# A change to a kernel

A Trainium2 kernel in raw Bass. Each change is traced through the code before it is run; then its result is given, and at the end why.

## The inputs

From the reference program:

~~~python
D_MODEL = 2048
BATCH = 1
SEQ = 256
DEPTH = 2
S5_WIDTH = D_MODEL // 4
S5_GROUP = 16
S5_GROUPS = S5_WIDTH // S5_GROUP
S5_STATE = 64
HEAD_DIM = 64
ATTN_HEADS = 8
ATTN_KV_HEADS = 2
ATTN_WIDTH = ATTN_HEADS * HEAD_DIM
IDX_HEADS = 4
IDX_DIM = 64
TOPK_MAX = 256
Q_BLOCK = 128
SSD_WIDTH = D_MODEL // 2
SSD_HEAD_DIM = 64
SSD_HEADS = SSD_WIDTH // SSD_HEAD_DIM
SSD_GROUPS = 2
SSD_STATE = 128
SSD_CONV = 4
SSD_CHUNK = 128
SSD_XBC = SSD_WIDTH + 2 * SSD_GROUPS * SSD_STATE
MEM_LEN = 256
MEM_HEADS = 4
MEM_WIDTH = MEM_HEADS * HEAD_DIM
N_BRANCH = 4
ROPE_THETA = 500000.0
ROPE_DIM = HEAD_DIM // 4
DEEPNORM_ALPHA = (2 * DEPTH) ** 0.25
DEEPNORM_BETA = (8 * DEPTH) ** -0.25
LN_EPS = 1e-5
RMS_EPS = 1e-5
IN_WIDTH = sum(w for _, w in SPLITS)
kernel_name = "hybrid_s5_dsa_ssd_deepnorm"
~~~

The reference program's inputs, by name, type and shape:

~~~text
x: float32 [1, 256, 2048]
mem: float32 [1, 256, 2048]
positions: int32 [1, 256]
w_in: float32 [2, 2048, 13908]
b_gate: float32 [2, 8192]
s5_lam_re: float32 [2, 32, 64]
s5_lam_im: float32 [2, 32, 64]
s5_log_dt: float32 [2, 32]
s5_b_re: float32 [2, 32, 64, 16]
s5_b_im: float32 [2, 32, 64, 16]
s5_c_re: float32 [2, 32, 16, 64]
s5_c_im: float32 [2, 32, 16, 64]
s5_d: float32 [2, 32, 16]
s5_w_glu: float32 [2, 512, 512]
s5_b_glu: float32 [2, 512]
ssd_conv_w: float32 [2, 4, 1536]
ssd_conv_b: float32 [2, 1536]
ssd_dt_bias: float32 [2, 16]
ssd_a_log: float32 [2, 16]
ssd_d: float32 [2, 16]
ssd_norm_g: float32 [2, 1024]
mem_w_kv: float32 [2, 2048, 512]
w_br_s5: float32 [2, 512, 2048]
w_br_attn: float32 [2, 512, 2048]
w_br_ssd: float32 [2, 1024, 2048]
w_br_mem: float32 [2, 256, 2048]
w_out: float32 [2, 2048, 2048]
ln_g: float32 [2, 2048]
ln_b: float32 [2, 2048]
~~~

## The kernel

This version passes the check below. Parts that the changes do not touch are left out, as marked.

~~~python
import math
from contextlib import ExitStack
import numpy as np
import concourse.bass as bass
from concourse import mybir
F32 = mybir.dt.float32
I32 = mybir.dt.int32
ALU = mybir.AluOpType
ACT = mybir.ActivationFunctionType
AX = mybir.AxisListType
P = 128
D = 2048
SEQ = 256
DEPTH = 2
KT = D // P
MT = SEQ // P
BANK = 512
# ... lines 18 to 21 left out
HD = 64
AH, AKV, IH = 8, 2, 4
TOPK = 64
SSDW, SSDH, SSDN, SSDG = 1024, 16, 128, 2
XBC = SSDW + 2 * SSDG * SSDN
XT = XBC // P
CONV = 4
MEMH = 4
NB = 4
ROPE = 16
# ... lines 32 to 39 left out
GELU_C = math.sqrt(2.0 / math.pi)
# ... lines 41 to 44 left out
KB = (S5W + AH * HD + SSDW + MEMH * HD) // P
SLOT = KB * P
NSLOT = 3
ROPED = AH + AKV + IH + 1
# ... lines 49 to 53 left out
PARAMS = (('lre', PAIRS), ('lim', PAIRS), ('ldt', PAIRS), ('bre', PAIRS * H5), ('bim', PAIRS * H5),
          ('cre', PAIRS * H5), ('cim', PAIRS * H5), ('dsk', PAIRS), ('bglu', S5W // P), ('cw', XT * CONV),
          ('cb', XT), ('dtb', SSDH), ('alog', SSDH), ('dh', SSDH), ('ng', SSDW // P), ('bg', KT * NB))
PW = sum(n for _, n in PARAMS)
# ... lines 58 to 61 left out
    _o += _w
STREAM = ([('u5', i) for i in range(4)] + [('small', 0)] + [('xbc', i) for i in range(XT)]
          + [('tok', i) for i in range(8)] + [('z5', i) for i in range(4)] + [('glu', 0)]
          + [('zssd', i) for i in range(8)] + [('zatt', i) for i in range(4)]
# ... lines 66 to 72 stand in the diff
def build(nc, x, x_t, mem_t, pos, w, par, ln_g, ln_b, out):
    ctx = ExitStack()
    with ctx:
        def sb(name, shape, dt=F32):
            return ctx.enter_context(nc.sbuf_tensor(name, shape, dt))
# ... lines 78 to 82 left out
        xT = sb("xT", [P, KT, SEQ])
        ring = sb("ring", [P, NSLOT, SLOT])
        memT = sb("memT", [P, KT, SEQ])
        merged = memT
        yT = sb("yT", [P, KB, SEQ])
# ... lines 88 to 97 left out
        U = sb("U", [P, PAIRS, C5])
        wide = sb("wide", [P, 2 * D])
        W5 = wide[:, :].rearrange("p (r g n) -> p r g n", r=2, g=PAIRS)
        xs = wide[:, 0:D].rearrange("p (m n) -> p m n", m=MT)
# ... lines 102 to 104 left out
        GD = sb("GD", [P, 2, PAIRS, Q5 + 1, 2 * H5])
        BD = sb("BD", [P, 2, PAIRS, 2 * H5])
# ... lines 107 to 111 left out
        zssd = sflat.rearrange("p (m n) -> p m n", m=MT)
# ... lines 113 to 121 left out
        LG = gflat[:, 0:2 * BANK].rearrange("p (a n) -> p a n", a=2)
# ... lines 123 to 131 left out
        zatt = xflat[:, 0:1024].rearrange("p (f t) -> p f t", f=4)
        qmT = xflat[:, 1024:1536].rearrange("p (f t) -> p f t", f=2)
        kmT = xflat[:, 1536:2048].rearrange("p (f t) -> p f t", f=2)
        zmem = xflat[:, 2048:2560].rearrange("p (f t) -> p f t", f=2)
        vm = xflat[:, 2560:3072].rearrange("p (m n) -> p m n", m=MT)
# ... lines 137 to 139 left out
        Bt = sb("Bt", [P, SSDG, SSDN])
        prev = U[:, :, :].rearrange("p g c -> p (g c)")
        cbT = sb("cbT", [P, MT, SSDG, P])
        seg = sb("seg", [P, 2, BANK])
# ... lines 144 to 148 left out
        tg = sb("tg", [P, 2, NB, SEQ])
# ... lines 150 to 154 left out
        gp = [ctx.enter_context(nc.psum_tensor(f"gp{i}", [P, BANK], F32)) for i in range(4)]
        sp = [ctx.enter_context(nc.psum_tensor(f"sp{i}", [P, BANK], F32)) for i in range(4)]
        slot_full = [sem(f"slot_full{i}") for i in range(NSLOT)]
# ... lines 158 to 175 left out
        def pv(name, rows=P):
            a, b = PO[name]
            return prm[0:rows, a:b]
        def after(eng, s):
            n = [0]
            def link(ins, also=None):
                n[0] += 1
                ins.then_inc(s, 1)
                eng.wait_ge(s, n[0])
            return link
        def signals(eng, step):
            count = {}
            def tell(ins, s):
                count[s.num] = count.get(s.num, 0) + 1
                ins.then_inc(s, 1)
                eng.wait_ge(s, count[s.num])
# ... lines 192 to 204 left out
        with nc.Block() as block:
            @block.sync
            def _(s):
                s.dma_start(posi[:], pos).then_inc(c_in, 16)
                s.dma_start(xT[:], x_t).then_inc(x_in, 16)
# ... lines 210 to 213 left out
            def _(g):
# ... lines 215 to 232 left out
            def _(v):
# ... lines 234 to 247 left out
            def _(a):
# ... lines 249 to 254 left out
        JOBS = ([('u5', i, 1) for i in range(4)] + [('small', 0, 2)] + [('xbc', i, 1) for i in range(XT)]
# ... lines 256 to 258 left out
                + [('zmem', i, 1) for i in range(2)] + [('vmem', 0, 2)])
        START = {}
        nbank = 0
        for name, i, b in JOBS:
            START[name, i] = nbank
            nbank += b
        NPROJ = nbank
        LAST = {('small', 0): AT['small', 0], ('tok', 0): AT['tok', 3], ('tok', 1): AT['tok', 7],
                ('zssd', 0): AT['zssd', 3], ('zssd', 1): AT['zssd', 7], ('vmem', 0): AT['vmem', 1]}
# ... lines 268 to 273 stand in the diff
            return P if sparse and qb == 0 else SEQ
        def steps(c):
            return slice(CONV - 1 + c * P, CONV - 1 + (c + 1) * P)
        dt, da, acs, eacs, dec = (dts[:, i] for i in range(5))
        xdd = mg[:, :, :].rearrange("p a n -> p (a n)")
        with nc.Fori(0, DEPTH) as layer:
            with nc.Block() as block:
                @block.sync
                def _(s):
                    s.dma_start(prm[:], par[bass.ds(layer, 1)].rearrange("a p n -> p (a n)")).then_inc(par_in, 16)
                    for n, (kind, i) in enumerate(STREAM):
                        if n >= NSLOT:
                            s.wait_ge(units_done, n - NSLOT + 1)
                        wd = WIDTH.get(kind, UNIT)
                        src = w[kind][bass.ds(layer, 1), i].rearrange("a p n -> p (a n)")
# ... lines 289 to 295 stand in the diff
                            s.dma_start(lng, ln_g[bass.ds(layer, 1)].to_broadcast([P, D])).then_inc(lng_in, 16)
                            s.dma_start(lnb, ln_b[bass.ds(layer, 1)].to_broadcast([P, D])).then_inc(lnb_in, 16)
                    for m in range(MT):
                        s.wait_ge(ln_done, m + 1)
# ... lines 300 to 302 left out
                def _(g):
# ... lines 304 to 321 left out
                def _(t):
                    def unit(kind, i=0):
                        n = AT[kind, i]
                        t.wait_ge(slot_full[n % NSLOT], 16 * (n // NSLOT + 1))
                        return ring[:, n % NSLOT, :]
                    def bank_free(n):
                        if n >= 4:
                            t.wait_ge(taken, n - 3)
                    def proj_t(kind, i, moving=xT):
                        b = START[kind, i]
                        wt = unit(kind, i)
                        bank_free(b)
                        for k in range(KT):
# ... lines 335 to 341 stand in the diff
                        for j in range(n):
                            wt = unit(kind, i * n + j)
                            for m in range(MT):
                                for k in range(per):
                                    kk = j * per + k
# ... lines 347 to 352 stand in the diff
                        mm.then_inc(done, 1)
                    for i in range(4):
                        proj_t('u5', i)
                    proj_m('small', 0, 1, SMALL)
# ... lines 357 to 363 left out
                    for q in range(4):
                        t.wait_ge(w5_out, 5 + q)
                        for j in range(4):
                            gi = 4 * q + j
                            for r in range(2):
                                mm = t.matmul(sp[q][0:32, j * P:(j + 1) * P], BD[:, r, gi, :],
                                              GD[:, r, gi, 0:Q5, :].rearrange("p j h -> p (j h)"),
                                              start=r == 0, stop=r == 1)
                        mm.then_inc(k5_ps, 1)
                    for i in range(0, 6):
                        proj_t('xbc', i)
                    t.wait_ge(taken, 4)
                    t.wait_ge(k5_out, 4)
                    for q in range(4):
                        r, half = q % 2, q // 2
                        for j in range(8):
                            gi = 8 * half + j
                            mm = t.matmul(sp[q][:, j * C5:(j + 1) * C5], W5[:, r, gi, :], U[:, gi, :],
                                          start=True, stop=True)
                        mm.then_inc(in5_ps, 1)
# ... lines 384 to 392 left out
                    for c in range(MT):
                        for g in range(SSDG):
                            n = c * SSDG + g
                            mm = t.matmul(sp[1][:, n * P:(n + 1) * P], xb[:, 8 + g, steps(c)],
                                          xb[:, 10 + g, steps(c)], start=True, stop=True)
                    mm.then_inc(cb_ps, 1)
                    for n in range(5):
                        if n >= 2:
                            t.wait_ge(xs_out, n - 1)
# ... lines 402 to 407 left out
                    t.wait_ge(xs_out, 5)
                    for half in range(2):
                        for j in range(8):
# ... lines 411 to 413 left out
                            for r in range(2):
                                mm = t.matmul(o, GD[:, r, gi, 1:Q5 + 1, :].rearrange("p j h -> p (j h)"),
                                              ST[:, 0:C5, r, gi], start=False, stop=r == 1)
                        mm.then_inc(y5_ps, 1)
# ... lines 418 to 428 left out
                    wt = unit('glu')
                    t.wait_ge(y5_out, 2)
                    for j in range(4):
                        for k in range(4):
                            mm = t.matmul(sp[2 + j // 2][:, (j % 2) * SEQ:(j % 2 + 1) * SEQ],
                                          wt[:, k * BANK + j * P:k * BANK + (j + 1) * P], y5[:, k, :],
                                          start=k == 0, stop=k == 3)
                    mm.then_inc(units_done, 1)
                    t.wait_ge(qk_out, 4)
                    for qb in range(MT):
                        nk = (qb + 1) * P
                        if qb:
                            t.wait_ge(ix_out, 1)
                        for h in range(IH):
                            r = slice(HD * (h % 2), HD * (h % 2 + 1))
                            mm = t.matmul(sp[h % 2][:, (h // 2) * SEQ:(h // 2) * SEQ + nk],
# ... lines 445 to 527 stand in the diff
                        tiles = keys_of(b) // P
                        for n, (f, half) in enumerate(heads):
                            for s in range(tiles):
                                v = (tok[:, s, C_V + half * HD:C_V + (half + 1) * HD] if sparse else
                                     vm[:, s, (2 * f + half) * HD:(2 * f + half + 1) * HD])
                                blk = n * tiles + s
                                o = n % (len(heads) // 2)
# ... lines 535 to 542 stand in the diff
                            wt = unit('gate', NB * d + b)
                            if b == 0 and d >= 2:
                                t.wait_ge(gate_t, NB * (d - 1))
                            for k in range(KT):
# ... lines 547 to 560 stand in the diff
                        for j in range(4):
                            wt = unit('out', 4 * c + j)
                            for m in range(MT):
                                if j == 0 and c >= 2:
                                    t.wait_ge(res_done, 2 * (c - 2) + m + 1)
                                for k in range(4):
                                    kk = 4 * j + k
                                    mm = t.matmul(gp[2 * (c % 2) + m][:], merged[:, kk, m * P:(m + 1) * P],
                                                  wt[:, k * BANK:(k + 1) * BANK], start=kk == 0, stop=kk == KT - 1)
                            mm.then_inc(units_done, 1)
                    for n in range(8):
                        m, q = n // 4, n % 4
                        t.wait_ge(ln_done, m + 1)
                        if n >= 4:
                            t.wait_ge(xt_out, n - 3)
                        four(sp[q], [xtok[:, m, f * P:(f + 1) * P] for f in range(4 * q, 4 * q + 4)], xt_ps)
                @block.scalar
                def _(a):
                    def done(kind, i=0):
                        a.wait_ge(units_done, LAST.get((kind, i), AT[kind, 0] + i) + 1)
                        return START[kind, i]
                    def copy(o, i, **k):
                        return a.activation(o, i, ACT.Copy, **k)
                    a.wait_ge(par_in, 16)
                    a.activation(s5s[:, 0], pv('ldt'), ACT.Exp).then_inc(disc_act, 1)
                    a.wait_ge(disc_arg, 1)
                    a.activation(s5s[:, 1], s5s[:, 1], ACT.Exp)
                    a.activation(dts[:, 5, 0], pv('alog'), ACT.Exp).then_inc(a_step, 1)
                    a.activation(s5s[:, 3:5], s5s[:, 3:5], ACT.Sin).then_inc(disc_act, 1)
                    for i in range(4):
                        b = done('u5', i)
                        for pr in range(4):
                            src = gp[b % 4][32 * pr:32 * pr + 32, 0:SEQ].rearrange("p (c q) -> p q c", q=Q5)
                            for q in range(Q5):
                                ins = copy(U[32 * q:32 * q + 32, 4 * i + pr, :], src[:, q, :])
                        ins.then_inc(taken, 1)
                    b = done('small')
                    for m in range(MT):
                        copy(tok[:, m, 2 * BANK:TOKW], gp[(b + m) % 4][:, 0:SMALL]).then_inc(taken, 1)
                    a.wait_ge(dt_arg, 1)
                    a.activation(dts[:, 6], dts[:, 6], ACT.Exp).then_inc(dt_exp, 1)
# ... lines 602 to 605 left out
                    for q in range(4):
                        a.wait_ge(k5_ps, q + 1)
                        copy(K5[:, q * BANK:(q + 1) * BANK], sp[q][0:32, :]).then_inc(k5_out, 1)
# ... lines 609 to 612 left out
                    for s in range(Q5):
                        ins = copy(T5[32 * s:32 * s + 32, :, 32 * s:P], k5v[:, :, 0:P - 32 * s])
                    ins.then_inc(t5_out, 1)
                    def xbc_evac(i):
                        b = done('xbc', i)
                        copy(xb[:, i, CONV - 1:], gp[b % 4][:, 0:SEQ]).then_inc(taken, 1)
# ... lines 619 to 628 left out
                    for q in range(4):
                        r, half = q % 2, q // 2
# ... lines 631 to 637 left out
                    for i in range(2):
                        b = done('tok', i)
                        for m in range(MT):
                            copy(tok[:, m, i * BANK:(i + 1) * BANK], gp[(b + m) % 4][:]).then_inc(taken, 1)
# ... lines 642 to 644 left out
                    a.activation(dec[:, 0], dec[:, 0], ACT.Exp).then_inc(acs_exp, 1)
                    for n in range(5):
                        a.wait_ge(xs_ps, n + 1)
                        bank = sp[2 + n % 2]
                        (copy(xs[:, n // 2, (n % 2) * BANK:(n % 2 + 1) * BANK], bank[:]) if n < 4 else
                         copy(Bt[:].rearrange("p g n -> p (g n)"), bank[:, 0:SSDG * P])).then_inc(xs_out, 1)
                    def z_evac(bank, cols, dst, th_dst):
                        copy(dst, bank[:, 0:cols])
                        a.activation(th_dst, bank[:, 0:cols], ACT.Tanh, scale=0.5).then_inc(taken, 1)
# ... lines 654 to 656 left out
                    for n in range(4):
                        a.wait_ge(qk_ps, n + 1)
                        m, h = n // 2, n % 2
                        copy(qkT[:, 4 * h:4 * h + 4, m * P:(m + 1) * P],
                             sp[n % 2][:].rearrange("p (f t) -> p f t", f=4)).then_inc(qk_out, 1)
                    a.wait_ge(gelu_arg, 1)
                    a.activation(LG.rearrange("p a n -> p (a n)"), LG.rearrange("p a n -> p (a n)"), ACT.Tanh,
                                 scale=GELU_C).then_inc(gelu_t, 1)
                    a.wait_ge(units_done, AT['glu', 0] + 1)
                    a.wait_ge(half_done, 1)
                    for j in range(4):
# ... lines 668 to 732 stand in the diff
                        copy(xT[:, 4 * q:4 * q + 4, m * P:(m + 1) * P],
                             sp[q][:].rearrange("p (f t) -> p f t", f=4)).then_inc(xt_out, 1)
                    a.wait_ge(xt_out, 8)
                @block.vector
                def _(v):
                    link, tell = signals(v, v_step)
                    tt, ts, stt = v.tensor_tensor, v.tensor_scalar, v.scalar_tensor_tensor
                    v.wait_ge(par_in, 16)
                    lre, lim = pv('lre'), pv('lim')
# ... lines 742 to 832 left out
                    v.wait_ge(taken, b + 2)
# ... lines 834 to 855 left out
                    def conv(i):
                        v.wait_ge(taken, START['xbc', i] + 1)
# ... lines 858 to 875 left out
                    v.wait_ge(taken, START['tok', 1] + 2)
# ... lines 877 to 901 left out
                    v.wait_ge(xs_out, 4)
# ... lines 903 to 912 left out
                    for hf in range(2):
                        v.wait_ge(y5_ps, hf + 1)
                        for j in range(8):
                            gi = 8 * hf + j
                            dst = y5[32 * (gi % 4):32 * (gi % 4) + 32, gi // 4, :].rearrange("p (c q) -> p q c", q=Q5)
                            for q in range(Q5):
                                ins = v.tensor_copy(dst[:, q, :], sp[2 + hf][32 * q:32 * q + 32, j * C5:(j + 1) * C5])
# ... lines 920 to 928 left out
                    v.wait_ge(taken, START['z5', 3] + 1)
# ... lines 930 to 932 left out
                    for qb in range(MT):
                        nk = (qb + 1) * P
                        sc, sm = sco[:, 0:nk], stm[:, 0:nk]
                        v.wait_ge(ix_ps, qb + 1)
                        for h in range(IH):
                            ps = sp[h % 2][:, (h // 2) * SEQ:(h // 2) * SEQ + nk]
                            ins = ts(sm if h else sc, ps, 0.0, wi[:, qb, h:h + 1], ALU.max, ALU.mult)
                            if h == IH - 1:
                                tell(ins, ix_out)
                                v.wait_ge(ix_out, qb + 1)
# ... lines 943 to 946 left out
                        vis = seen[:, SEQ - nk:SEQ]
# ... lines 948 to 950 left out
                            link(v.match_replace(sc, top[:], sc, TAKEN))
                        link(ts(sc, sc, TAKEN / 1.5, MASKED, ALU.is_gt, ALU.mult))
                        link(tt(amask[:, qb, 0:nk], sc, vis, ALU.add))
                    v.wait_ge(glu_t, 4)
# ... lines 955 to 963 stand in the diff
                        if n >= 2:
                            v.wait_ge(yd_ps, n - 1)
                        v.wait_ge(ab_ps, n + 1)
                        link(tt(sg, sp[0][:].rearrange("p (h l) -> p h l", h=4),
                                acs[:, c, 4 * rd:4 * rd + 4].unsqueeze(2).to_broadcast([P, 4, P]), ALU.subtract))
                        tell(tt(sg, sg, maskT[:].unsqueeze(1).to_broadcast([P, 4, P]), ALU.add), seg_done)
                    def seg_mul(n):
                        c, rd = n // 4, n % 4
                        sg = seg[:, n % 2].rearrange("p (h l) -> p h l", h=4)
                        v.wait_ge(seg_exp, n + 1)
                        tell(tt(sg, sg, cbT[:, c, rd // 2].unsqueeze(1).to_broadcast([P, 4, P]), ALU.mult), m_done)
                    def y_in(c):
                        v.wait_ge(yd_ps, 4 * (c + 1))
                        for b in range(2):
                            d = xs[:, c, b * BANK:(b + 1) * BANK]
                            tell(tt(d, d, sp[2 + b][:], ALU.add), yd_out)
                    for n in range(8):
                        seg_arg(n)
                        if n:
# ... lines 983 to 988 stand in the diff
                        tell(tt(tmp, sp[1][:].rearrange("p (h e) -> p h e", e=HD),
                           eacs[:, 1, 8 * g:8 * g + 8].unsqueeze(2).to_broadcast([P, 8, HD]),
                           ALU.mult), yo_out)
# ... lines 992 to 999 stand in the diff
                    link(stt(xsf, xsf, 0.5, zsf, ALU.mult, ALU.mult))
                    for m in range(MT):
                        for g in range(SSDG):
                            y = xs[:, m, g * BANK:(g + 1) * BANK]
                            link(stt(cv.rearrange("p a n -> p (a n)"), y, 1.0, y, ALU.mult, ALU.mult,
                                     accum_out=rms[:, 0, m, g:g + 1]))
                    tell(ts(rms[:, 0], rms[:, 0], 1.0 / BANK, RMS_EPS, ALU.mult, ALU.add), rms_arg)
                    v.wait_ge(rms_pow, 1)
                    for m in range(MT):
                        for g in range(SSDG):
# ... lines 1010 to 1022 stand in the diff
                        v.wait_ge(lg_ps, b + 1)
                        if b >= 2:
# ... lines 1025 to 1031 stand in the diff
                                         amask[:, qb, 0:nk].unsqueeze(1).to_broadcast([P, nh // 2, nk]),
                                         ALU.mult, ALU.add))
                            else:
                                link(ts(lh, ps, ATT_SCALE, None, ALU.mult))
                        tell(v.tensor_reduce(smx[:, 0, b % 2, 0:nh], lg, AX.X, ALU.max, negate=True), lg_out)
                    def normed(b):
                        nk, nh = keys_of(b), len(BATCH[b][2])
                        v.wait_ge(lg_exp, b + 1)
                        link(v.reciprocal(smx[:, 2, b % 2, 0:nh], smx[:, 1, b % 2, 0:nh]))
                        lg = LG[:, b % 2].rearrange("p (h k) -> p h k", h=nh)
                        tell(tt(lg, lg, smx[:, 2, b % 2, 0:nh].unsqueeze(2).to_broadcast([P, nh, nk]),
                           ALU.mult), p_done)
                    def gated(b):
                        sparse, qb, heads = BATCH[b]
                        v.wait_ge(o_ps, b + 1)
                        f, n = heads[0][0], len(heads) // 2
                        z = (zatt if sparse else zmem)[:, f:f + n, qb * P:(qb + 1) * P]
# ... lines 1049 to 1061 stand in the diff
                        v.wait_ge(units_done, AT['branch', d] + 1)
                        v.wait_ge(gate_t, NB * (d + 1))
                        for i in range(2):
                            link(stt(mg[:, i], tg[:, d % 2, 2 * i:2 * i + 2].rearrange("p b n -> p (b n)"), 1.0,
                                     sp[pair + i][:], ALU.add, ALU.mult))
                        link(tt(mg[:, 0], mg[:, 0], mg[:, 1], ALU.add))
                        tell(tt(merged[:, d, :], mg[:, 0, 0:SEQ], mg[:, 0, SEQ:], ALU.add), mg_done)
                        v.wait_ge(mg_done, d + 1)
                    v.wait_ge(ax_done, 1)
                    for c in range(4):
                        v.wait_ge(units_done, AT['out', 4 * c + 3] + 1)
                        for m in range(MT):
                            n = MT * c + m
                            xv = xtok[:, m, c * BANK:(c + 1) * BANK]
                            tell(stt(xv, gp[2 * (c % 2) + m][:], 0.5, xv, ALU.mult, ALU.add), res_done)
                            v.wait_ge(res_done, n + 1)
                            link(v.bn_stats(st6[:, m, c, :], xv))
                    v.wait_ge(lng_in, 16)
                    v.wait_ge(lnb_in, 16)
                    gf, bf = lng, lnb
                    for m in range(MT):
                        link(v.bn_aggr(mv[:, m, 0:2], st6[:, m].rearrange("p c s -> p (c s)")))
                        tell(ts(mv[:, m, 2:3], mv[:, m, 1:2], LN_EPS, None, ALU.add), var_done)
# ... lines 1085 to 1091 left out
def kernel(**inputs):
# ... lines 1093 to 1126 left out
    def state(m):
        rest = m.shape[3:]
        m = m.reshape((DEPTH, PAIRS, 2, P5) + rest)
        return np.moveaxis(m, 1, 3).reshape(DEPTH, P, -1)
# ... lines 1131 to 1164 left out
~~~

## The check

Each version is built for the chip and then run in the instruction-level simulator with its race detector on. The run must end, and the outputs must be finite and agree with the reference within bounds. A version can fail by a data race, a semaphore race, a deadlock, NaN or inf, wrong values, a read of memory that it has not written, or a refusal by the build. The simulator fills memory that was never written with NaN and refuses most reads of bytes that still belong to an earlier tile. The race detector takes semaphore waits and drains, with what follows from them, as order. Queue order serves between TensorE's matmuls and transposes, except in the row-tile case below; on another engine it does not order a compute instruction's write after an earlier compute instruction's read, whatever the distance. It also counts as data races, when nothing orders them, two engines on one PSUM bank and 32-partition quadrant, reads included; two matmuls from different row tiles of one tiling mode into one bank and quadrant; and two Pool instructions in which different Q7 cores both read or both write the same 16 partitions, the cores being counted from each operand's start partition. A wait on an engine's compute instruction covers its earlier compute instructions. Most reads of SBUF or PSUM bytes last written under another tensor's name are refused, padding included.

## Change 1, to the kernel above

~~~diff
--- before.py
+++ after.py
@@ -66,7 +66,9 @@
           + [('qmem', i) for i in range(2)] + [('kmem', i) for i in range(2)] + [('zmem', i) for i in range(2)]
           + [('vmem', i) for i in range(2)])
 for _d in range(KT):
-    STREAM += [('gate', NB * _d + _b) for _b in range(NB)] + [('branch', _d)]
+    STREAM += [('gate', NB * _d + _b) for _b in range(NB)]
+    if _d:
+        STREAM += [('branch', 0), ('branch', 1)] if _d == 1 else [('branch', _d)]
 STREAM += [('out', i) for i in range(16)]
 AT = {u: n for n, u in enumerate(STREAM)}
 WIDTH = {'small': KT * SMALL, 'branch': SLOT}
@@ -268,6 +270,7 @@
         BATCH = ([(True, 0, [(2 * j, 0), (2 * j + 1, 0), (2 * j, 1), (2 * j + 1, 1)]) for j in range(2)]
                  + [(True, 1, [(j, 0), (j, 1)]) for j in range(4)]
                  + [(False, qb, [(j, 0), (j, 1)]) for qb in range(MT) for j in range(2)])
+        NSPARSE = sum(sparse for sparse, _, _ in BATCH)
         KOF = [(0, 4), (4, 8), (8, 16), (16, 18)]
         def keys_of(b):
             sparse, qb, _ = BATCH[b]
@@ -289,7 +292,7 @@
                         s.dma_start(ring[:, n % NSLOT, 0:wd], src).then_inc(slot_full[n % NSLOT], 16)
                         if n == 3:
                             s.dma_start(memT[:], mem_t).then_inc(mem_in, 16)
-                        if n == AT['gate', NSLOT + 1]:
+                        if n == AT['gate', NSLOT + 2 * NB]:
                             s.wait_ge(ys_ps, 4)
                             s.dma_start(xtok, out.rearrange("(m p) n -> p m n", p=P)).then_inc(x_in, 16)
                             s.wait_ge(o_ps, len(BATCH))
@@ -335,7 +338,7 @@
                             mm = t.matmul(gp[b % 4][:, 0:SEQ], wt[:, k * P:(k + 1) * P], moving[:, k, :],
                                           start=k == 0, stop=k == KT - 1)
                         mm.then_inc(units_done, 1)
-                    def proj_m(kind, i, n, cols, src=xT):
+                    def proj_m(kind, i, n, cols, src=xT, then=lambda j: None):
                         b = START[kind, i]
                         per = KT // n
                         bank_free(b + 1)
@@ -347,6 +350,7 @@
                                     mm = t.matmul(gp[(b + m) % 4][:, 0:cols], src[:, kk, m * P:(m + 1) * P],
                                                   wt[:, k * cols:(k + 1) * cols], start=kk == 0, stop=kk == KT - 1)
                             mm.then_inc(units_done, 1)
+                            then(j)
                     def four(out_bank, tiles, done):
                         for j, tile in enumerate(tiles):
                             mm = t.transpose(out_bank[:, j * P:(j + 1) * P], tile, ident[:])
@@ -445,83 +449,69 @@
                                           qkT[r, 5 + h // 2, qb * P:(qb + 1) * P], qkT[r, 7, 0:nk],
                                           start=True, stop=True)
                         mm.then_inc(ix_ps, 1)
-                    for i in range(2):
-                        proj_m('zssd', i, 4, BANK)
-                    t.wait_ge(xdt_done, 1)
-                    t.wait_ge(xs_out, 5)
-                    t.wait_ge(glu_t, 4)
-                    for g in range(SSDG):
-                        t.matmul(sp[2 + g][:], Bt[:, g, :], xdd[:, g * BANK:(g + 1) * BANK], start=True,
-                                 stop=True).then_inc(st_ps, 1)
-                    t.wait_ge(ix_out, 2)
                     def diag(n):
                         c, rd = n // 4, n % 4
                         t.wait_ge(m_done, n + 1)
+                        if n == 4:
+                            t.wait_ge(yd_out, 2)
                         for j in range(4):
                             h = 4 * rd + j
                             mm = t.matmul(sp[2 + h // 8][:, (h % 8) * HD:(h % 8 + 1) * HD],
                                           seg[:, n % 2, j * P:(j + 1) * P], xdt[:, c, h * HD:(h + 1) * HD],
                                           start=True, stop=True)
                         mm.then_inc(yd_ps, 1)
-                    t.wait_ge(st_out, 2)
-                    for n in range(8):
+                    def ssd_round(n):
                         if n:
                             t.wait_ge(seg_done, n)
+                        else:
+                            t.wait_ge(ix_out, 2)
+                            t.wait_ge(st_out, 2)
                         for j in range(4):
                             h = 4 * (n % 4) + j
                             mm = t.matmul(sp[0][:, j * P:(j + 1) * P], da[:, n // 4, h:h + 1].to_broadcast([P, P]),
                                           tri[:], start=True, stop=True)
                         mm.then_inc(ab_ps, 1)
-                        if n == 5:
-                            t.wait_ge(yd_out, 2)
                         if n:
                             diag(n - 1)
-                    for g in range(SSDG):
+                    def carried(g):
                         if g:
                             t.wait_ge(yo_out, 1)
                         t.matmul(sp[1][:], xb[:, 10 + g, steps(1)], prev[:, g * BANK:(g + 1) * BANK],
                                  start=True, stop=True).then_inc(yo_ps, 1)
+                    def state():
+                        t.wait_ge(xdt_done, 1)
+                        t.wait_ge(xs_out, 5)
+                        t.wait_ge(glu_t, 4)
+                        for g in range(SSDG):
+                            t.matmul(sp[2 + g][:], Bt[:, g, :], xdd[:, g * BANK:(g + 1) * BANK], start=True,
+                                     stop=True).then_inc(st_ps, 1)
+                    proj_m('zssd', 0, 4, BANK, then=lambda j: state() if j == 0 else ssd_round(j - 2) if j > 1 else None)
+                    proj_m('zssd', 1, 4, BANK, then=lambda j: ssd_round(j + 2))
+                    proj_t('zatt', 0)
+                    ssd_round(6)
+                    proj_t('zatt', 1)
+                    ssd_round(7)
+                    proj_t('zatt', 2)
+                    carried(0)
                     diag(7)
-                    for i in range(4):
-                        proj_t('zatt', i)
+                    proj_t('zatt', 3)
+                    carried(1)
                     for i in range(2):
                         proj_t('qmem', i)
-                    t.wait_ge(mem_in, 16)
-                    for i in range(2):
-                        proj_t('kmem', i, memT)
-                    for i in range(2):
-                        proj_t('zmem', i)
-                    proj_m('vmem', 0, 2, MEMH * HD, memT)
-                    t.wait_ge(yd_out, 4)
-                    for n in range(4):
-                        t.wait_ge(ys_done, n // 2 + 1)
-                        if n >= 2:
-                            t.wait_ge(ys_out, n - 1)
-                        h = 4 * (n % 2)
-                        four(sp[2 + n % 2], [xs[:, n // 2, (h + j) * P:(h + j + 1) * P] for j in range(4)], ys_ps)
-                    t.wait_ge(ys_out, 4)
-                    t.wait_ge(yo_out, 2)
-                    t.wait_ge(taken, NPROJ)
                     def logits(b):
                         sparse, qb, heads = BATCH[b]
                         nk = keys_of(b)
-                        if b >= 2:
-                            t.wait_ge(lg_out, b - 1)
+                        if b:
+                            t.wait_ge(lg_out, b)
                         for n, (f, half) in enumerate(heads):
                             r = slice(HD * half, HD * (half + 1))
                             q = (qkT if sparse else qmT)[r, f, qb * P:(qb + 1) * P]
                             k = qkT[r, 4, 0:nk] if sparse else kmT[r, f, 0:nk]
                             c = (n % (len(heads) // 2)) * nk
-                            mm = t.matmul(gp[2 * (b % 2) + half][:, c:c + nk], q, k, start=True, stop=True)
+                            mm = t.matmul(sp[half][:, c:c + nk], q, k, start=True, stop=True)
                         mm.then_inc(lg_ps, 1)
-                    logits(0)
-                    for b, (sparse, qb, heads) in enumerate(BATCH):
-                        if b + 1 < len(BATCH):
-                            logits(b + 1)
-                        t.wait_ge(p_done, b + 1)
-                        if b:
-                            t.wait_ge(pt_out, b)
-                        four(sp[2], [LG[:, b % 2, j * P:(j + 1) * P] for j in range(4)], pt_ps)
+                    def weighted(b):
+                        sparse, qb, heads = BATCH[b]
                         t.wait_ge(pt_out, b + 1)
                         if b:
                             t.wait_ge(o_out, b)
@@ -535,8 +525,50 @@
                                 mm = t.matmul(sp[3][HD * half:HD * (half + 1), o * P:(o + 1) * P], v,
                                               pT[:, b % 2, blk * P:(blk + 1) * P], start=s == 0, stop=s == tiles - 1)
                         mm.then_inc(o_ps, 1)
-                    t.wait_ge(s5_done, 1)
-                    t.wait_ge(o_out, len(BATCH))
+                    def attend(b):
+                        if b < len(BATCH):
+                            t.wait_ge(p_done, b + 1)
+                            if b:
+                                t.wait_ge(pt_out, b)
+                            four(sp[2], [LG[:, b % 2, j * P:(j + 1) * P] for j in range(4)], pt_ps)
+                        if b:
+                            weighted(b - 1)
+                        if b + 1 < len(BATCH):
+                            if b == NSPARSE - 1:
+                                t.wait_ge(taken, START['kmem', 1] + 1)
+                            elif b == NSPARSE:
+                                t.wait_ge(taken, NPROJ)
+                            logits(b + 1)
+                    def ys_turn(m):
+                        t.wait_ge(ys_done, m + 1)
+                        for q in range(2):
+                            if m:
+                                t.wait_ge(ys_out, q + 1)
+                            four(sp[2 + q], [xs[:, m, (4 * q + j) * P:(4 * q + j + 1) * P] for j in range(4)], ys_ps)
+                    t.wait_ge(yo_out, 2)
+                    logits(0)
+                    proj_t('kmem', 0, memT)
+                    t.wait_ge(yd_out, 4)
+                    attend(0)
+                    proj_t('kmem', 1, memT)
+                    attend(1)
+                    for i in range(2):
+                        proj_t('zmem', i)
+                        attend(2 + i)
+                    proj_m('vmem', 0, 2, MEMH * HD, memT, then=lambda j: attend(4 + j))
+                    def branch(d):
+                        pair = 2 * (d % 2)
+                        wt = unit('branch', d)
+                        if d >= 2:
+                            t.wait_ge(mg_done, d - 1)
+                        elif d == 0:
+                            t.wait_ge(s5_done, 1)
+                            t.wait_ge(ys_out, 4)
+                        for b, (lo, hi) in enumerate(KOF):
+                            for k in range(lo, hi):
+                                mm = t.matmul(sp[pair + b // 2][:, (b % 2) * SEQ:(b % 2 + 1) * SEQ],
+                                              wt[:, k * P:(k + 1) * P], yT[:, k, :], start=k == lo, stop=k == hi - 1)
+                        mm.then_inc(units_done, 1)
                     for d in range(KT):
                         pair = 2 * (d % 2)
                         for b in range(NB):
@@ -547,14 +579,17 @@
                                 mm = t.matmul(gp[pair + b // 2][:, (b % 2) * SEQ:(b % 2 + 1) * SEQ],
                                               wt[:, k * P:(k + 1) * P], xT[:, k, :], start=k == 0, stop=k == KT - 1)
                             mm.then_inc(units_done, 1)
-                        wt = unit('branch', d)
-                        if d >= 2:
-                            t.wait_ge(mg_done, d - 1)
-                        for b, (lo, hi) in enumerate(KOF):
-                            for k in range(lo, hi):
-                                mm = t.matmul(sp[pair + b // 2][:, (b % 2) * SEQ:(b % 2 + 1) * SEQ],
-                                              wt[:, k * P:(k + 1) * P], yT[:, k, :], start=k == lo, stop=k == hi - 1)
-                        mm.then_inc(units_done, 1)
+                            n = NSPARSE + NB * d + b
+                            if n <= len(BATCH):
+                                attend(n)
+                            elif n <= len(BATCH) + MT:
+                                if n == len(BATCH) + 1:
+                                    t.wait_ge(o_out, len(BATCH))
+                                ys_turn(n - len(BATCH) - 1)
+                        if d == 0:
+                            continue
+                        for dd in ([0, 1] if d == 1 else [d]):
+                            branch(dd)
                     t.wait_ge(mg_done, KT)
                     t.wait_ge(gate_t, NB * KT)
                     for c in range(4):
@@ -668,65 +703,93 @@
                         a.activation(pT[:, j // 2, (j % 2) * SEQ:(j % 2 + 1) * SEQ],
                                      sp[2 + j // 2][:, (j % 2) * SEQ:(j % 2 + 1) * SEQ], ACT.Tanh, scale=0.5,
                                      bias=bgh[:, KT * NB + j:KT * NB + j + 1]).then_inc(glu_t, 1)
+                    for g in range(SSDG):
+                        a.wait_ge(st_ps, g + 1)
+                        copy(prev[:, g * BANK:(g + 1) * BANK], sp[2 + g][:]).then_inc(st_out, 1)
                     a.wait_ge(z_done, 1)
                     tgf = tg[:].rearrange("p a b n -> p (a b n)").rearrange("p (m n) -> p m n", m=MT)
-                    for i in range(2):
+                    def seg_act(n):
+                        a.wait_ge(seg_done, n + 1)
+                        a.activation(seg[:, n % 2], seg[:, n % 2], ACT.Exp).then_inc(seg_exp, 1)
+                    def zssd_evac(i):
                         b = done('zssd', i)
                         for m in range(MT):
                             z_evac(gp[(b + m) % 4], BANK, zssd[:, m, i * BANK:(i + 1) * BANK],
                                    tgf[:, m, i * BANK:(i + 1) * BANK])
-                    for g in range(SSDG):
-                        a.wait_ge(st_ps, g + 1)
-                        copy(prev[:, g * BANK:(g + 1) * BANK], sp[2 + g][:]).then_inc(st_out, 1)
-                    for n in range(8):
-                        a.wait_ge(seg_done, n + 1)
-                        a.activation(seg[:, n % 2], seg[:, n % 2], ACT.Exp).then_inc(seg_exp, 1)
-                    a.wait_ge(z_done, 2)
-                    for i in range(4):
+                    def zatt_evac(i):
                         b = done('zatt', i)
                         z_evac(gp[b % 4], SEQ, zatt[:, i, :], tg[:, 0, i, :])
+                    seg_act(0)
+                    zssd_evac(0)
+                    for n in range(1, 5):
+                        seg_act(n)
+                    zssd_evac(1)
+                    seg_act(5)
+                    a.wait_ge(z_done, 2)
+                    zatt_evac(0)
+                    seg_act(6)
+                    zatt_evac(1)
+                    seg_act(7)
+                    zatt_evac(2)
+                    zatt_evac(3)
                     for i in range(2):
                         b = done('qmem', i)
                         copy(qmT[:, i, :], gp[b % 4][:, 0:SEQ]).then_inc(taken, 1)
-                    for i in range(2):
-                        b = done('kmem', i)
-                        copy(kmT[:, i, :], gp[b % 4][:, 0:SEQ]).then_inc(taken, 1)
-                    for i in range(2):
-                        b = done('zmem', i)
-                        z_evac(gp[b % 4], SEQ, zmem[:, i, :], tg[:, 1, i, :])
-                    b = done('vmem')
-                    for m in range(MT):
-                        copy(vm[:, m, :], gp[(b + m) % 4][:, 0:MEMH * HD]).then_inc(taken, 1)
-                    ng = pv('ng')
-                    for n in range(4):
-                        a.wait_ge(ys_ps, n + 1)
-                        for j in range(4):
-                            f = 4 * (n % 2) + j
-                            ins = copy(yT[:, 8 + f, (n // 2) * P:(n // 2 + 1) * P], sp[2 + n % 2][:, j * P:(j + 1) * P],
-                                       scale=ng[:, f:f + 1])
-                        ins.then_inc(ys_out, 1)
-                    for b, (sparse, qb, heads) in enumerate(BATCH):
-                        nk = keys_of(b)
+                    def softmax(b):
+                        nh, nk = len(BATCH[b][2]), keys_of(b)
                         a.wait_ge(lg_out, b + 1)
-                        for n in range(len(heads)):
+                        for n in range(nh):
                             v = LG[:, b % 2, n * nk:(n + 1) * nk]
                             ins = a.activation(v, v, ACT.Exp, bias=smx[:, 0, b % 2, n:n + 1],
                                                accum_out=smx[:, 1, b % 2, n:n + 1])
                         ins.then_inc(lg_exp, 1)
+                    def turned(b):
                         a.wait_ge(pt_ps, b + 1)
                         if b >= 2:
                             a.wait_ge(o_ps, b - 1)
                         copy(pT[:, b % 2], sp[2][:]).then_inc(pt_out, 1)
-                    for d in range(KT):
-                        if d >= 2:
-                            a.wait_ge(mg_done, d - 1)
-                        else:
-                            a.wait_ge(z_done, 3)
-                        for b in range(NB):
+                    def gate_tanh(d, b):
+                        for b in (b, b + 1):
                             a.wait_ge(units_done, AT['gate', NB * d + (b | 1)] + 1)
                             a.activation(tg[:, d % 2, b, :], gp[2 * (d % 2) + b // 2][:, (b % 2) * SEQ:(b % 2 + 1) * SEQ],
                                          ACT.Tanh, scale=0.5,
                                          bias=bgh[:, NB * d + b:NB * d + b + 1]).then_inc(gate_t, 1)
+                    ng = pv('ng')
+                    def ys_evac(m):
+                        for q in range(2):
+                            a.wait_ge(ys_ps, 2 * m + q + 1)
+                            for j in range(4):
+                                f = 4 * q + j
+                                ins = copy(yT[:, 8 + f, m * P:(m + 1) * P], sp[2 + q][:, j * P:(j + 1) * P],
+                                           scale=ng[:, f:f + 1])
+                            ins.then_inc(ys_out, 1)
+                    for n in range(NSPARSE):
+                        softmax(n)
+                        if n < 2:
+                            b = done('kmem', n)
+                            copy(kmT[:, n, :], gp[b % 4][:, 0:SEQ]).then_inc(taken, 1)
+                        elif n < 4:
+                            b = done('zmem', n - 2)
+                            z_evac(gp[b % 4], SEQ, zmem[:, n - 2, :], tg[:, 1, n - 2, :])
+                        turned(n)
+                    b = done('vmem')
+                    for m in range(MT):
+                        copy(vm[:, m, :], gp[(b + m) % 4][:, 0:MEMH * HD]).then_inc(taken, 1)
+                    for n in range(NSPARSE, len(BATCH)):
+                        softmax(n)
+                        if n == NSPARSE + 1:
+                            a.wait_ge(z_done, 4)
+                            gate_tanh(0, 0)
+                        turned(n)
+                    gate_tanh(0, 2)
+                    ys_evac(0)
+                    gate_tanh(1, 0)
+                    ys_evac(1)
+                    gate_tanh(1, 2)
+                    for d in range(2, KT):
+                        a.wait_ge(mg_done, d - 1)
+                        gate_tanh(d, 0)
+                        gate_tanh(d, 2)
                     for n in range(8):
                         m, q = n // 4, n % 4
                         a.wait_ge(xt_ps, n + 1)
@@ -955,9 +1018,6 @@
                     link(stt(yf, pT.rearrange("p a n -> p (a n)"), 1.0, yf, ALU.add, ALU.mult))
                     tell(stt(yT[:, 0:4, :].rearrange("p a t -> p (a t)"), yf, 0.25, zf, ALU.mult,
                         ALU.mult), s5_done)
-                    v.wait_ge(taken, START['zssd', 1] + 2)
-                    zsf = zssd.rearrange("p m n -> p (m n)")
-                    tell(stt(zsf, tg[:].rearrange("p a b n -> p (a b n)"), 1.0, zsf, ALU.add, ALU.mult), z_done)
                     def seg_arg(n):
                         c, rd = n // 4, n % 4
                         sg = seg[:, n % 2].rearrange("p (h l) -> p h l", h=4)
@@ -983,6 +1043,12 @@
                             seg_mul(n - 1)
                         if n == 4:
                             y_in(0)
+                        if n == 5:
+                            v.wait_ge(taken, START['zssd', 1] + 2)
+                            zsf = zssd.rearrange("p m n -> p (m n)")
+                            tell(stt(zsf, tg[:].rearrange("p a b n -> p (a b n)"), 1.0, zsf, ALU.add, ALU.mult),
+                                 z_done)
+                    seg_mul(7)
                     for g in range(SSDG):
                         v.wait_ge(yo_ps, g + 1)
                         tmp = cv.rearrange("p a n -> p (a n)").rearrange("p (h e) -> p h e", e=HD)
@@ -992,8 +1058,6 @@
                         v.wait_ge(yo_out, g + 1)
                         d = x4[:, 1, 8 * g:8 * g + 8]
                         link(tt(d, d, tmp, ALU.add))
-                        if g == 0:
-                            seg_mul(7)
                     y_in(1)
                     v.wait_ge(yd_out, 4)
                     v.wait_ge(z_done, 2)
@@ -1010,13 +1074,10 @@
                             y = xs[:, m, g * BANK:(g + 1) * BANK]
                             ins = ts(y, y, rms[:, 1, m, g:g + 1], None, ALU.mult)
                         tell(ins, ys_done)
-                    v.wait_ge(taken, START['zmem', 1] + 1)
+                    v.wait_ge(taken, START['zatt', 3] + 1)
                     zaf = zatt[:].rearrange("p a t -> p (a t)")
                     zmf = zmem[:].rearrange("p a t -> p (a t)")
-                    link(stt(zaf, tg[:, 0].rearrange("p b n -> p (b n)"), 1.0, zaf, ALU.add, ALU.mult))
-                    tell(stt(zmf, tg[:, 1, 0:2].rearrange("p b n -> p (b n)"), 1.0, zmf, ALU.add,
-                        ALU.mult), z_done)
-                    v.wait_ge(z_done, 3)
+                    tell(stt(zaf, tg[:, 0].rearrange("p b n -> p (b n)"), 1.0, zaf, ALU.add, ALU.mult), z_done)
                     def scaled(b):
                         sparse, qb, heads = BATCH[b]
                         nk, nh = keys_of(b), len(BATCH[b][2])
@@ -1025,7 +1086,7 @@
                             v.wait_ge(pt_ps, b - 1)
                         lg = LG[:, b % 2].rearrange("p (h k) -> p h k", h=nh)
                         for half in range(2):
-                            ps = gp[2 * (b % 2) + half][:, 0:SEQ].rearrange("p (h k) -> p h k", k=nk)
+                            ps = sp[half][:, 0:SEQ].rearrange("p (h k) -> p h k", k=nk)
                             lh = lg[:, half * nh // 2:(half + 1) * nh // 2]
                             if sparse:
                                 link(stt(lh, ps, ATT_SCALE,
@@ -1049,13 +1110,15 @@
                         k = KOF[1 if sparse else 3][0]
                         tell(stt(yT[:, k + f:k + f + n, qb * P:(qb + 1) * P], sp[3][:, 0:n * P].rearrange("p (f t) -> p f t", f=n),
                             0.5, z, ALU.mult, ALU.mult), o_out)
-                    scaled(0)
                     for b in range(len(BATCH)):
-                        if b + 1 < len(BATCH):
-                            scaled(b + 1)
+                        scaled(b)
                         normed(b)
                         if b:
                             gated(b - 1)
+                        if b == NSPARSE - 1:
+                            v.wait_ge(taken, START['zmem', 1] + 1)
+                            tell(stt(zmf, tg[:, 1, 0:2].rearrange("p b n -> p (b n)"), 1.0, zmf, ALU.add,
+                                ALU.mult), z_done)
                     gated(len(BATCH) - 1)
                     for d in range(KT):
                         pair = 2 * (d % 2)
~~~

### Trace

1. Hunks in order.
 - STREAM: `branch 0` moves after the gates of `_d == 1`, so the tail runs gate 0-3, gate 4-7, branch 0, branch 1, gate 8-11, branch 2, and so on.
 - `NSPARSE`: counts the sparse entries of `BATCH`.
 - Sync: the `xtok` reload moves to gate `NSLOT + 2 * NB`.
 - `proj_m`: gains `then(j)` after each unit.
 - TensorE SSD: rounds are interleaved with `zssd` and `zatt`; `sp[0..3]`, `seg_done`, `m_done`, `yd_out`, `st_out`, `yo_out`.
 - TensorE attention: logits move from `gp` to `sp[0]`/`sp[1]`; `attend` is spread over kmem, zmem, vmem and the gates; `taken` waits move inside `attend`.
 - TensorE gates: `attend`, `ys_turn` and `branch` follow; `gp[0..3]`.
 - ScalarE: matching reorder; `tg`, `gate_t`, `taken`, `pt_out`.
 - VectorE: `z_done` split over new places, `seg_mul(7)` moved, `scaled` reads `sp[half]`.

2. Stream against the consumer. TensorE runs gates 0-3, hits `if d == 0: continue`, runs gates 4-7, then `for dd in ([0, 1] if d == 1 else [d])`. This equals the STREAM order, so `AT` and `units_done` counts agree. Closed.

3. Does the sync queue block itself? `BATCH` has 2 + 4 + 4 = 10 entries and `NSPARSE` = 6. The stop is at gate 11, after its own load was issued. `ys_ps` 4 needs `ys_turn(1)`, with n = 12 = 6 + 4*1 + 2, after gate 6. `o_ps` 10 comes from `attend(10)` at n = 10, after gate 4. Both precede gate 8 on TensorE, whose units are loaded already. No cycle.

4. SSD rounds, could they deadlock?
 - `ssd_round(0)` waits `st_out` 2; ScalarE makes those copies before `z_done` 1, and `state()` was issued after zssd unit 0.
 - Round 1 issues `ab_ps` 2, then `diag(0)` waits `m_done` 1. VectorE runs `seg_arg(0)`, `seg_arg(1)`, `seg_mul(0)`, and the last needs `seg_exp` 1, which `seg_act(0)` gives ahead of `zssd_evac(0)`.
 - Round 5: `diag(4)` waits `yd_out` 2, made by `y_in(0)` at n == 4 after `yd_ps` 4 from round 4. It also waits `m_done` 5, which needs `seg_act(4)`, placed before `zssd_evac(1)`.
 - At n == 5 VectorE waits `taken` for zssd 1, whose last unit precedes round 5.
 - `seg_act(5)` precedes `a.wait_ge(z_done, 2)`, and `seg_act(7)` precedes `zatt_evac(2)`; `diag(7)` comes after `carried(0)` and needs `seg_mul(7)`, which now precedes the wait on `yo_ps`.
 The chain progresses.

5. Logits in `sp[0]`/`sp[1]`. The last reader of `sp[0]` is `seg_arg(7)`, before `m_done` 8, on which `diag(7)` waits. The last reader of `sp[1]` is the carried product; `t.wait_ge(yo_out, 2)` stands before `logits(0)`. Later, `if b: t.wait_ge(lg_out, b)` orders `logits(b)` after `scaled(b - 1)`. `sp[2]` and `sp[3]` are freed by `t.wait_ge(yd_out, 4)` before `attend(0)`. Closed.

6. `tg` reuse. The zatt writes to `tg[:, 0]` follow `z_done` 2, whose producer read all of `tg`. The zmem writes go to `tg[:, 1]`. `gate_tanh(0, 0)` follows `z_done` 4, which comes after both the zatt read (3) and the zmem read (4). `z_done` 4 is told at b == 5 on VectorE, and ScalarE waits for it after `softmax(7)`. That softmax needs `scaled(7)`, later on VectorE, so there is no cycle. Closed.

7. The `gp` banks at the join from projections to gates. The old code had `t.wait_ge(taken, NPROJ)` before attention and so before any gate. In the new code that wait stands only in `attend`: `elif b == NSPARSE: t.wait_ge(taken, NPROJ)`, that is in `attend(6)`.
 Banks by job: u5 4, small 2, xbc 12 (`XBC` 1536 / 128), tok 4, z5 4, zssd 4, zatt 4, qmem 2, kmem 2, zmem 2, vmem 2, a total of 42. Part of the JOBS list is left out, but the printed unit counts and the waits `START['tok', 1] + 2`, `START['z5', 3] + 1`, `START['zssd', 1] + 2` and `START['zatt', 3] + 1` fix these widths, and `vmem` is last. So `START['vmem', 0]` = 40 and its banks are `gp[0]` and `gp[1]`.

8. Is gate 0 ordered after the vmem evacuation of `gp[0]`? The last TensorE calls before the gates are the two `then` calls of vmem: `attend(4)` and `attend(5)`.
 - `attend(5)` waits `p_done` 6 and `pt_out` 5, and transposes (`pt_ps` 6). `weighted(4)` waits `pt_out` 5 and `o_out` 4. Then `b == NSPARSE - 1` waits `taken >= START['kmem', 1] + 1` = 38, and `logits(6)` waits `lg_out` 6.
 - Gate 0 (d = 0, b = 0) then has only `unit('gate', 0)`, a slot wait, and `if b == 0 and d >= 2`, which is false. It writes `gp[0][:, 0:SEQ]` with `start=k == 0`.
 - `attend(6)`, which holds the `NPROJ` wait, is called at n = 6 + 0 + 0, after gate 0's matmuls and their `units_done`.

9. What ScalarE does meanwhile. The loop `for n in range(NSPARSE)` ends with `softmax(5)` and `turned(5)`; only then does it run `copy(vm[:, m, :], gp[(b + m) % 4][:, 0:MEMH * HD])`, with m = 0 reading `gp[0][:, 0:256]`. `turned(5)` gives `pt_out` 6, and TensorE has waited only for 5. `p_done` 6 rests on `lg_exp` 6 from `softmax(5)`, earlier than the copy. `taken` 38 covers kmem 1 only; vmem's copies are increments 41 and 42. Nothing that TensorE observed covers the copy.

10. Could the slot wait help? Gate 0's load is held by `s.wait_ge(units_done, n - NSLOT + 1)`, which TensorE alone raises, and sync has no wait on ScalarE there. The VectorE wait on `taken` for zmem 1 (40) is after `normed(5)` and `gated(4)`, so `p_done` 6 does not carry it, and 40 would not reach 41 anyway. The order is missing in the code itself. The Trainium skill's PSUM page says that a TensorE write and a ScalarE read in one bank and quadrant collide, and that the hardware does not arbitrate.

11. Remaining gates. Gate 1, also in `gp[0]`, and gates 2-3 in `gp[2]`... in fact `gp[1]`, since `pair` is 0 and `b // 2` is 1, follow `attend(6)` and its `NPROJ` wait. Gates 4-7 use `gp[2]`/`gp[3]`, tenants zmem 38 and 39, covered too. From d = 2 the `gate_t` wait serves. Only gate 0 is exposed.

12. Branch side: `branch(0)` waits `s5_done` and `ys_out` 4, and comes after `o_out` 10; its `sp[0]`/`sp[1]` were last read by `scaled(9)`, which `p_done` 10 covers. `branch(1)` takes `sp[2]`/`sp[3]` after `ys_out` 4 and `o_out` 10. Closed.

13. Weighing: one fault, certain in the order graph: gate 0's matmul writes `gp[0]` while ScalarE's first vmem copy may still read it. The detector takes only waits as order between the two engines, so a report of unordered access to one PSUM bank is expected, before any wrong values in `vm` would reach the output comparison. No deadlock or unwritten read was found ahead of it.

Verdict before the run: it fails with a data race (chance of passing: 5 in 100).

### Result

The version failed with a data race.

~~~text
PsumBankConflict: PSUM bank conflict (core 0): Activation READ(gp0) and the earlier PE WRITE(gp0) both use PSUM bank 0, partitions 0-31, and nothing orders them: the earlier instruction is PE instruction #1015 and engine Activation is only synchronized with PE instructions through #1004.
Prior Instruction I-2634 :  PE Matmult out=[dt.float32@gp0_set:[[512, 128], [1, 256]]] in=[dt.float32@xT_set+1024:[[4096, 128], [1, 256]], dt.float32@ring_set+5120:[[6912, 128], [1, 128]]] start_tensor_calc=False stop_tensor_calc=False tile_size=(128, 128) tile_position=(0, 0) 
Current Instruction I-4654 : ACT Activation wait:S[units_done]>=50 out=[dt.float32@xb_set+2560:[[3108, 128], [1, 256]]] in=[dt.float32@gp0_set:[[512, 128], [1, 256]], 0, 1, 0] func=ActivationFunctionType.Copy  update:S[taken]++1
~~~

## Trying a fix

Steps 8 to 10 found it: PE #1015 is gate 0's write, the Activation after units_done>=50 is the first vm copy. The taken wait must precede gate 0. The change also dropped t.wait_ge(mem_in, 16) before kmem reads memT; it returns.

~~~diff
--- before.py
+++ after.py
@@ -537,6 +537,4 @@
                             if b == NSPARSE - 1:
                                 t.wait_ge(taken, START['kmem', 1] + 1)
-                            elif b == NSPARSE:
-                                t.wait_ge(taken, NPROJ)
                             logits(b + 1)
                     def ys_turn(m):
@@ -548,4 +546,5 @@
                     t.wait_ge(yo_out, 2)
                     logits(0)
+                    t.wait_ge(mem_in, 16)
                     proj_t('kmem', 0, memT)
                     t.wait_ge(yd_out, 4)
@@ -557,4 +556,5 @@
                         attend(2 + i)
                     proj_m('vmem', 0, 2, MEMH * HD, memT, then=lambda j: attend(4 + j))
+                    t.wait_ge(taken, NPROJ)
                     def branch(d):
                         pair = 2 * (d % 2)
~~~

The wait for taken 42 now precedes every gate and still precedes logits(7) and the vm reads. It cannot deadlock: the vm copies need turned(5), whose pt_ps 6 and o_ps 4 come from attend(5) and attend(4), both issued earlier. The mem_in wait has its old count and its DMA is issued at unit 3. The remaining risk is a race through an alias in left-out lines that the bank conflict hid. Chance of passing: 85 in 100.

The patched version passed the check.

The run confirms that the patch cures the fault within the check; the patched version was not run on a chip. Gate 0 gives up its overlap with the `vmem` copies. `taken` 41 would do for `gp[0]`, with 42 before gate 2. The `mem_in` wait is not proven: the failing run passed the `kmem` reads with no report there.

## Why change 1 failed

The rule is in the message and on the Trainium skill's PSUM page: TensorE and ScalarE must not use one bank and quadrant unordered. Before the change, `t.wait_ge(taken, NPROJ)` stood ahead of all attention and so of every gate.

By that page a chip can fail too, since the hardware does not arbitrate and a collision raises an error and mostly returns wrong data to the reader; a gate 0 that ran ahead of the copy would also overwrite `vm`'s source.

The trace in hindsight. Steps 7 to 10 decided it, and they hold. Step 7 rested partly on a JOBS list with lines left out; the message settles it, since its bank and its ScalarE instruction are those of the first `vmem` copy. The pair the trace named is the reported pair. The trace did not list the removal of `t.wait_ge(mem_in, 16)`. The patched version bears out the closures of the stream order, SSD rounds, logits banks, `tg` reuse and branches within the check.

To carry over. When a phase-wide wait on evacuated PSUM banks is moved into an interleaved helper, check for each bank that its first new writer still follows the wait covering its last reader, here gate 0 against the `vmem` copy.
